# A change to a kernel

A Trainium2 kernel in Tile. Each change is traced through the code before it is run; then its result is given, and at the end why.

## The inputs

From the reference program:

~~~python
D_MODEL = 1024
BATCH = 1
SEQ = 256
DEPTH = 2
N_MIXERS = 2
N_META = 16
GDN_HEADS = 8
GDN_HEAD_DIM = 128
GDN_WIDTH = GDN_HEADS * GDN_HEAD_DIM
GDN_CONV = 4
CHUNK = 64
META_PAD = (-N_META) % CHUNK
SC_WIDTH = D_MODEL
SC_CONV = 3
D_FF = 2816
FFN_CONV = 3
N_LAYERS_A = (DEPTH + 1) // 2
N_LAYERS_B = DEPTH // 2
ALPHA = (2.0 * DEPTH) ** 0.25
BETA_INIT = (8.0 * DEPTH) ** -0.25
LN_EPS = 1e-5
RMS_EPS = 1e-6
L2_EPS = 1e-6
DEPTH_2 = 1
FOURIER_GROUPS = 4
FOURIER_WIDTH = D_MODEL // 2
FOURIER_GROUP_DIM = FOURIER_WIDTH // FOURIER_GROUPS
MLA_HEADS = 8
QK_NOPE_DIM = 64
QK_ROPE_DIM = 32
V_HEAD_DIM = (D_MODEL // 2) // MLA_HEADS
Q_LORA_RANK = 384
KV_LORA_RANK = 256
Q_BLOCK = 128
ROPE_THETA = 10000.0
NORM_EPS = 1e-6
N_ADA = 9
W_IN_COLS = FOURIER_WIDTH + Q_LORA_RANK + KV_LORA_RANK + QK_ROPE_DIM + 2 * D_MODEL
SPLIT_1 = FOURIER_WIDTH
SPLIT_2 = SPLIT_1 + Q_LORA_RANK
SPLIT_3 = SPLIT_2 + KV_LORA_RANK
SPLIT_4 = SPLIT_3 + QK_ROPE_DIM
_drawn_inputs = setup_inputs
def setup_inputs(seed=0):
    out = dict(first_inputs(seed))
    for name, value in second_inputs(seed + 1).items():
        if name != "x":
            out[name + "_2"] = value
    return out
def setup_inputs(seed=0):
    import zlib
    import numpy as np
    out = dict(_drawn_inputs(seed))
    spreads = {}
    factors = {'a_norm': 8.0,
     'ada_b_2': 4.644,
     'ffn1_norm_2': 8.0,
     'mix_norm_2': 8.0,
     'q_norm_2': 8.0,
     'w_q_up_2': 8.0,
     'kv_norm_2': 8.0,
     'w_kv_up_2': 4.573,
     'w_mla_out_2': 4.599,
     'ffn2_norm_2': 64.0,
     'final_norm_2': 8.847}
    for name, (base, spread) in spreads.items():
        noise = np.random.default_rng([zlib.crc32(name.encode()), seed]).standard_normal(out[name].shape)
        drawn = base * np.exp(spread * noise) if base else spread * noise
        out[name] = __import__('jax').numpy.asarray(drawn.astype(out[name].dtype))
    for name, factor in factors.items():
        out[name] = (out[name] * factor).astype(out[name].dtype)
    return out
~~~

## The kernel

This version passes the check below. Parts that the changes do not touch are left out, as marked.

~~~python
from contextlib import ExitStack, contextmanager
import numpy as np
import concourse.bass as bass
import concourse.tile as tile
from concourse import mybir
from concourse._compat import with_exitstack
F32 = mybir.dt.float32
F32R = mybir.dt.float32r
BF16 = mybir.dt.bfloat16
I32 = mybir.dt.int32
AF = mybir.ActivationFunctionType
ALU = mybir.AluOpType
# ... lines 13 to 15 left out
P = 128
D = 1024
KD = 8
# ... lines 19 to 21 left out
T = 272
H = 8
# ... lines 24 to 30 left out
OUTER = 4
LEAD = 6
NI = 17
def vec_layout():
    cols, at = {}, 0
    for name, n in (
        ("a_conv", 96), ("dtb", NI), ("a_log", NI), ("a_norm", 1),
# ... lines 38 to 40 left out
    ):
        cols[name] = (at, n)
        at += n
    return cols, at
VEC, NVEC = vec_layout()
CST = {n: (P * j, P) for j, n in enumerate(("ident", "ones", "triu", "same"))}
CST.update(pick=(4 * P, NI), head=(4 * P + NI, H), kind=(4 * P + NI + H, 2))
NCST = 4 * P + NI + H + 2
NDFT = 1280 + 3 + P
def constants():
# ... lines 51 to 57 left out
    cd = 2 * np.pi * (np.outer(i, i) % 128) / 128
    s = np.arange(256)
    cs = 2 * np.pi * (np.outer(s, s) % 256) / 256
    sc = 1.0 / np.sqrt(256.0 * 128.0)
    d1 = np.concatenate([np.cos(cd), np.sin(cd)], axis=1)
    d2 = np.stack([np.cos(cs) * sc, -np.sin(cs) * sc])
# ... lines 64 to 82 left out
    parts = [t[:n].reshape(-1, 16, P, P).transpose(0, 2, 1, 3).reshape(-1)]
    if n < mt * kt:
        parts.append(t[n:].transpose(1, 0, 2).reshape(-1))
    return np.concatenate(parts)
def colvec(a):
# ... lines 88 to 94 stand in the diff
    f32 = np.float32
    out = {}
    h = np.concatenate([i["meta"], i["x"][0]], axis=0)
    out["h0"] = np.ascontiguousarray(h.reshape(T, KD, P).transpose(2, 1, 0).reshape(P, KD * T))
    v = np.zeros((P, NVEC), f32)
    def put(name, a):
        v[:, VEC[name][0] : VEC[name][0] + VEC[name][1]] = a
    for n, s in (("a_conv", "a_conv"), ("b_conv", "b_conv"), ("f_conv", "ffn_conv"), ("a_norm", "a_norm"),
# ... lines 103 to 111 left out
    out["w_ba"] = wa[:, 4096:].reshape(KD, P, 16).transpose(1, 0, 2).reshape(P, 128)
    out["vec"] = v
    out["w_a"] = pack(wa[:, :4096], [{"q": 0, "k": 8, "v": 16, "z": 24}[x] + m for x, m in AIN], lead=OUTER)
    out["w_ao"] = pack(i["a_w_out"][0])
    out["w_b"] = pack(i["b_w_in"][0], BIN, lead=OUTER)
    out["w_bo"] = pack(i["b_w_out"][0])
    for l in range(2):
        out[f"w_up{l}"] = pack(i["ffn_w_up"][l], UPS, lead=OUTER)
        out[f"w_dn{l}"] = pack(i["ffn_w_down"][l])
    for n in (1, 2):
        out[f"w_gu{n}"] = pack(np.concatenate([i[f"ffn{n}_w_gate_2"][0], i[f"ffn{n}_w_up_2"][0]], axis=1), UPS, lead=OUTER)
        out[f"w_gd{n}"] = pack(i[f"ffn{n}_w_down_2"][0])
    wi = i["w_in_2"][0]
    out["w_ql"] = pack(wi[:, 512:1152], lead=OUTER)
    out["w_uf"] = pack(wi[:, :512])
    out["w_gl"] = pack(wi[:, 1184:])
# ... lines 128 to 130 left out
    out["w_kr"] = np.ascontiguousarray(kr.reshape(KD, P, 64).transpose(1, 0, 2).reshape(-1))
# ... lines 132 to 140 left out
    a = i["ada_w_2"][0].T.reshape(9, 4, 2, P, D).transpose(0, 1, 3, 2, 4)
    out["w_ada"] = np.ascontiguousarray(a).reshape(-1)
    out["c"] = np.ascontiguousarray(i["c_2"][0])
    out["pos"] = np.ascontiguousarray(i["positions_2"][0])
    out["cst"], out["join"], out["eye"], out["dft"] = constants()
    return {k: np.ascontiguousarray(x) for k, x in out.items()}
class Clock:
    ZERO, UNIT = 2000000, 1000
    def __init__(self, tc, t):
        self.tc, self.t, self.beside = tc, t, []
        self.early = 0.0
        self.set(t)
    def set(self, t):
        self.tc.cur_priority = self.ZERO + int(t * self.UNIT)
    def tick(self, us):
        self.t += us
        while self.beside and self.beside[0][0] <= self.t:
            self.t += self.beside.pop(0)[1]
        self.set(self.t)
    @contextmanager
    def at(self, t):
        self.set(t)
        yield
        self.set(self.t)
class Chain:
    def __init__(self, clock, t):
        self.clock, self.t = clock, t
    def __enter__(self):
        self.clock.set(self.t)
        return self
    def __exit__(self, *_):
        self.clock.beside.sort()
        self.clock.set(self.clock.t)
    def wait(self, us):
        self.t += us
        self.clock.set(self.t)
    def room(self, us):
        self.clock.beside.append((self.t, us))
class Stream:
    def __init__(self, clock, raw, hi, lo, ahead):
        self.clock, self.tc, self.nc = clock, clock.tc, clock.tc.nc
        self.raw, self.hi, self.lo, self.ahead = raw, hi, lo, ahead
        self.items, self.order, self.at, self.left = [], [], 0, []
    def add(self, ap, cols, widths, fns=None):
        assert sum(widths) == cols
        self.items.append([ap, cols, widths, fns or [None] * len(widths)])
    def matrix(self, ap, tiles, first=()):
        off, first = 0, list(first)
        while tiles:
            n = min(16, tiles)
            src = ap[off : off + P * P * n].rearrange("(p c) -> p c", p=P)
            if first:
                at = 0
                while at < 2048:
                    w = first.pop(0)
                    self.add(src[:, at : at + w], w, [w])
                    at += w
            else:
                self.add(src, P * n, [1024] * (n // 8) + ([n % 8 * P] if n % 8 else []))
            off += P * P * n
            tiles -= n
# ... lines 202 to 207 stand in the diff
            if extra:
                ap, fns = extra.pop(0)
                self.add(ap, 1024 * len(fns), [1024] * len(fns), fns)
    def finish(self):
        for i, (_, _, widths, fns) in enumerate(self.items):
            off = 0
            for w, fn in zip(widths, fns):
                self.order.append((i, off, w, fn))
                off += w
    def slice(self):
        nc, tc = self.nc, self.tc
# ... lines 219 to 225 stand in the diff
            self.clock.set(self.clock.t - self.ahead)
            n = self.at
            self.at += 1
            if fn is None:
                hi = self.hi.tile([P, 1024], F32R, tag="whi", name=f"whi{n}")
                lo = self.lo.tile([P, 1024], F32R, tag="wlo", name=f"wlo{n}")
                nc.scalar.activation(hi[:, :w], src, AF.Copy)
                nc.vector.tensor_tensor(lo[:, :w], src, hi[:, :w].bitcast(F32), ALU.subtract)
                self.clock.set(self.clock.t)
                return hi, lo, w
            fn(src)
            self.clock.set(self.clock.t)
# ... lines 238 to 243 left out
def program(ctx: ExitStack, tc, a, out, stop=None):
    nc = tc.nc
    V, S, G = nc.vector, nc.scalar, nc.gpsimd
    cp = ctx.enter_context(tc.tile_pool(name="cp", bufs=1))
    raw = ctx.enter_context(tc.tile_pool(name="raw", bufs=3))
    whi = ctx.enter_context(tc.tile_pool(name="whi", bufs=6))
    wlo = ctx.enter_context(tc.tile_pool(name="wlo", bufs=6))
# ... lines 251 to 261 left out
    def psum(**n):
        psum_now.close()
        banks.clear()
        for k, v in n.items():
            banks[k] = psum_now.enter_context(tc.tile_pool(name=uid("psp"), bufs=1, space=PSUM)), v
# ... lines 267 to 270 left out
    def ch_ps():
        return bank("cs")
    def tmp(tag, shape=(P, T), dt=F32, bufs=2):
        return tp.tile(list(shape), dt, tag=tag, name=uid(tag), bufs=bufs)
    clock = Clock(tc, 6.0)
    h0v = a["h0"].rearrange("p (k t) -> p k t", k=KD)
    cst = cp.tile([P, NCST], F32, name="cst")
    vec = cp.tile([P, NVEC], F32, name="vec")
    hb = cp.tile([P, KD, T], F32, name="hb")
    h = [hb[:, k, :] for k in range(KD)]
    def plane(tag, dt):
        return cp.tile([P, KD, T], dt, tag=tag, name=uid(tag))
# ... lines 283 to 285 left out
    rb_ = plane("rb", F32)
    r = [rb_[:, k, :] for k in range(KD)]
# ... lines 288 to 290 left out
    posi = cp.tile([P, 256], I32, name="posi")
    def C(name, lo=0, n=None):
        at, w = CST[name]
        return cst[:, at + lo : at + (w if n is None else lo + n)]
    def vc(name, j=0, n=1):
        at = VEC[name][0] + j
        return vec[:, at : at + n]
    def operand(s, c):
        return lambda k: (sets[s][0][:, k, c:], sets[s][1][:, k, c:])
    ident, ones = C("ident"), C("ones")
    st = Stream(clock, raw, whi, wlo, 9.0)
    acc, box = {}, {}
    def ada_part(j, m):
        def step(src):
            if "c" not in acc:
                acc["junk"] = adp.tile([P, 1024], F32, name="junk")
                acc["c"] = adp.tile([P, 1024], F32, name="crow")
                nc.sync.dma_start(acc["c"], c_d.rearrange("a b -> (a b)").partition_broadcast(P))
            V.scalar_tensor_tensor(acc["junk"], src, 1.0, acc["c"], ALU.mult, ALU.mult, accum_out=mod[:, 8 * j + m : 8 * j + m + 1])
            if m == 7:
                dst = mod[:, 8 * j : 8 * j + 8]
                V.tensor_tensor(dst, dst, vc("ada_b", 8 * j, 8), ALU.add)
                if j in (2, 8):
                    V.tensor_scalar(dst, dst, 0.5, None, ALU.mult)
# ... lines 315 to 349 stand in the diff
    c_d = dr.tile([8, P], F32, name="c_d")
    def first(t, dst, src):
# ... lines 352 to 364 stand in the diff
        S.activation(hi, src, AF.Copy)
        V.tensor_tensor(lo, src, hi.bitcast(F32), ALU.subtract)
    def split_by(src, g, hi, lo):
        S.activation(hi, src, AF.Copy, scale=g)
        V.scalar_tensor_tensor(lo, src, g, hi.bitcast(F32), ALU.mult, ALU.subtract)
    def mm3(ps, w, x, first, last):
        (wh, wl), (xh, xl) = w, x
        nc.tensor.matmul(ps, wh, xh, start=first, stop=False)
        nc.tensor.matmul(ps, wh, xl, start=False, stop=False)
        nc.tensor.matmul(ps, wl, xh, start=False, stop=last)
        clock.tick(3 * xh.shape[-1] / 2400)
    def mm4(chain, ps, x, y, first=True, last=True):
        nc.tensor.matmul(ps, x, y, start=first, stop=last)
        chain.room(max(x.shape[-1], y.shape[-1]) / 600)
    def mm9(chain, ps, w, x, first, last):
        (wh, wl), (xh, xl) = w, x
        nc.tensor.matmul(ps, wh, xh, start=first, stop=False)
        nc.tensor.matmul(ps, wh, xl, start=False, stop=False)
        nc.tensor.matmul(ps, wl, xh, start=False, stop=last)
        chain.room(3 * xh.shape[-1] / 2400)
    def turn(chain, ps, x, by=None):
        nc.tensor.transpose(ps, x, ident if by is None else by)
        chain.room(0.21 if by is None else 0.06)
    def project(ms, kt, x, evac, outer=0, before=None):
        ms = list(ms)
        n = {}
        if outer:
            pss = [mm_ps() for _ in range(outer)]
            for k in range(kt):
                if before:
                    before(k)
                for m in range(outer):
                    xk = x(ms[m])(k)
                    n[m] = xk[0].shape[-1]
                    mm3(pss[m][:, : n[m]], st.take(), xk, k == 0, k == kt - 1)
            for m in range(outer):
                with clock.at(clock.t - clock.early):
                    evac(ms[m], pss[m][:, : n[m]])
        for m in ms[outer:]:
            ps = mm_ps()
            xm = x(m)
            for k in range(kt):
                xk = xm(k)
                mm3(ps[:, : xk[0].shape[-1]], st.take(), xk, k == 0, k == kt - 1)
            with clock.at(clock.t - clock.early):
                evac(m, ps[:, : xk[0].shape[-1]])
    def roots_next(x):
        S.activation(tmp("early", (P, 1)), x[:, 0:1], AF.Abs_reciprocal_sqrt, scale=0.0, bias=eps6)
    def rsqrt_wide(y, x, scale, eps, w, e=0.0):
        t = tmp("nt", bufs=1)[:, : y.shape[-1]]
        S.activation(y, x, AF.Abs_reciprocal_sqrt, scale=scale, bias=eps)
# ... lines 416 to 419 left out
    def rsqrt_mean(y, ps, n, ps2=None):
# ... lines 421 to 425 left out
    class Layer:
        def __init__(self, c, j, root=False):
            self.c, self.n, self.j = c, T - c, j
            gb = vc("gb", 16 * j, 16).rearrange("p (k x) -> p k x", x=2)
            if root:
                both, gb = gb, tmp("gb4", (P, 8, 4), bufs=1)
                G.memset(gb, 0.0)
# ... lines 433 to 436 left out
            split(gb, *(x[:, :, c - gb.shape[-1] : c] for x in sets[0]))
        def gain(self, k):
            return vc("gb", 16 * self.j + 2 * k)
        def bias(self, k):
            return vc("gb", 16 * self.j + 2 * k + 1)
# ... lines 442 to 480 left out
        def finish(self, after=1.6):
            c, n = self.c, self.n
            with Chain(clock, clock.t + after) as ch:
                pa, pb = ch_ps()[:, :n], ch_ps()[:, :n]
                mm4(ch, pa, ones, self.sum[:, c:], True, False)
                mm4(ch, pb, ones, self.sq[:, c:], True, False)
                mm4(ch, pa, ones, r[7][:, c:], False, True)
                mm4(ch, pb, ones, self.last[:, c:], False, True)
                ch.wait(1.8)
                w, q = tmp("nv", bufs=1)[:, c:], tmp("nq", bufs=1)[:, c:]
                S.activation(q, pa, AF.Square, scale=0.5**0.5 / D)
                V.scalar_tensor_tensor(w, pb, -0.5 / D, q, ALU.mult, ALU.add)
                self.rstd = tmp("rstd", bufs=1)[:, c:]
                rsqrt_wide(self.rstd, w, -2.0, eps5, lambda: w, -0.5 * LN_EPS)
                self.nmr = q
                V.scalar_tensor_tensor(q, pa, -1.0 / D, self.rstd, ALU.mult, ALU.mult)
# ... lines 497 to 514 left out
        def project(self, mt, cols, evac):
            self.finish()
            self.apply()
            def ev(m, ps):
                x, b = self.behind(ps)
                evac(m, x[:, cols(m) - self.c :], b)
            x = operand(0, self.c - 2)
            project(range(OUTER), KD, lambda m: x, ev, outer=OUTER)
            project(range(OUTER, LEAD), KD, lambda m: x, ev)
            project(range(LEAD, mt), KD, lambda m: operand(1, cols(m)), evac)
# ... lines 525 to 529 left out
    def conv(x, c0, width, t0, taps, dst):
        n = T - t0
        o = t0 - c0
        S.activation(dst[:, t0:], x[:, o : o + n], AF.Copy, scale=taps(width - 1))
        for j in range(1, width):
            lo = max(t0, c0 + j)
            V.scalar_tensor_tensor(dst[:, lo:], x[:, lo - c0 - j : T - c0 - j], taps(width - 1 - j), dst[:, lo:], ALU.mult, ALU.add)
# ... lines 537 to 550 left out
    hset = operand(0, 0)
    for k in range(KD):
        split(h[k], *hset(k))
    with tc.tile_pool(name="gp", bufs=1) as gp:
        psum(cs=3, es=1, ss=1, ps=3)
# ... lines 556 to 565 left out
        def col(x, i, n=1):
            return x[:, i : i + n]
# ... lines 568 to 576 left out
        qb = gp.tile([P, H, T], F32, name="qb")
        qT = [qb[:, i, :] for i in range(H)]
        q0 = qb[:, :, 0:16]
        zs = r
        beta, gg, t1, t2, t3, poly = sm("beta"), sm("gg"), sm("t1"), sm("t2"), sm("t3"), sm("poly")
        gt, eg, ekd, egt, nea = sm("gt"), sm("eg"), sm("ekd"), sm("egt"), sm("nea")
        rk, rkb, rkd, rq, ms, sc = sm("rk"), sm("rkb"), sm("rkd"), sm("rq"), sm("ms"), sm("sc")
        gts = gp.tile([16, T], F32, name="gts")
        g0 = gp.tile([16, H, 16], F32, name="g0")
        v0 = gp.tile([P, H, 16], F32, name="v0")
# ... lines 587 to 600 left out
        S.activation(ident_b, ident, AF.Copy)
        S.activation(pick, C("pick")[: 3 * NI], AF.Copy)
        S.activation(pick_n, C("pick")[: 3 * NI], AF.Copy, scale=-1.0)
# ... lines 604 to 608 left out
        def rows(ch, x):
            t = tmp("pt3", (P, NI))
            V.tensor_copy(col(pb, 0, NI), x)
            V.tensor_tensor(t, x, col(pb, 0, NI), ALU.subtract)
            V.tensor_copy(col(pb, NI, NI), t)
            V.tensor_tensor(col(pb, 2 * NI, NI), t, col(pb, NI, NI), ALU.subtract)
            ps = ch_ps()
            nc.tensor.matmul(ps[: 3 * NI, :P], pb, ident_b, start=True, stop=True)
            y = gp.tile([3 * NI, P], BF16, tag="rows", name=uid("rows"), bufs=2)
            S.activation(y, ps[: 3 * NI, :P], AF.Copy)
            return y
        def spread(ps, w, x, first=True, last=True):
            nc.tensor.matmul(ps, w, x, start=first, stop=last)
        def wide(x, i):
            return col(x, i).to_broadcast([3 * NI, P])
        def gates(ch, pg):
            V.tensor_copy(gts, pg[:16, :T])
            V.tensor_tensor(g0, gts[:, 0:16].unsqueeze(1).to_broadcast([16, H, 16]),
                            C("head")[:16].unsqueeze(2).to_broadcast([16, H, 16]), ALU.mult)
            ch.wait(0.5)
# ... lines 629 to 633 left out
            S.activation(t1, pv[:, 0], AF.Exp, scale=-1.0)
            V.tensor_scalar(t1, t1, 1.0, None, ALU.add)
            V.reciprocal(beta, t1)
            V.tensor_tensor(t1, pv[:, 1], vc("dtb", 0, NI), ALU.add)
            V.scalar_tensor_tensor(t2, t1, -1.0, t1, ALU.mult, ALU.max)
            S.activation(t2, t2, AF.Exp, scale=-1.0)
            S.activation(nea, vc("a_log", 0, NI), AF.Exp)
# ... lines 641 to 643 left out
            V.tensor_tensor(t3, t2, t2, ALU.mult)
            V.tensor_scalar(poly, t3, 1.0 / 17, None, ALU.mult)
            for n in (15, 13, 11, 9, 7, 5, 3):
                V.scalar_tensor_tensor(poly, poly, 1.0 / n, t3, ALU.add, ALU.mult)
            V.scalar_tensor_tensor(poly, poly, 1.0, t2, ALU.add, ALU.mult)
# ... lines 649 to 655 stand in the diff
                mm4(ch, col(pc, at + 16), first, col(gg, 16))
            V.tensor_copy(gt, col(pc, 0, NI))
            y = rows(ch, gt)
            V.tensor_tensor(ekd, col(pc, NI, NI), gt, ALU.subtract)
            V.tensor_scalar(ekd, ekd, 0.0, None, ALU.min)
            S.activation(ekd, ekd, AF.Exp)
            S.activation(eg, gt, AF.Exp)
            S.activation(egt, col(pc, NI, NI), AF.Exp)
            em = i17(big("em"))
            pass
            for g in groups + [[16]]:
                ch.wait(0.1)
                ps = ch_ps()
                for j, i in enumerate(g):
                    spread(ps[:, sl(j)], wide(pick, i), y, True, False)
                    spread(ps[:, sl(j)], y, wide(pick_n, i), False, False)
# ... lines 672 to 681 stand in the diff
            ch.wait(0.6)
            for c in range(2):
                mm4(ch, col(ps, 8 * c + i), q[:, wins[c] : wins[c] + P], ones[:, 0:1])
        def roots(ch, dst, src, ss):
            S.activation(sq0, src, AF.Square)
            mm4(ch, col(ss, 16), flat(sq0), ones[:, 0:1])
            V.tensor_scalar(t1, col(ss, 0, NI), EPS, None, ALU.add)
            rsqrt_small(dst, t1, t2)
        pss = bank("ss")
        psq = pss[:, 32:]
        def ev_k(i, ps):
# ... lines 693 to 718 stand in the diff
            V.tensor_copy(k0t, hb[:, :, 0:16])
            roots(ch, rk, k0t, pss)
            V.tensor_tensor(t1, rk, beta, ALU.mult)
            V.tensor_tensor(rkb, t1, eg, ALU.mult)
            V.tensor_tensor(rkd, rk, ekd, ALU.mult)
            nmat = set1(0)
            ch.wait(3.6)
            y = rows(ch, t1)
            for g in groups + [[16]]:
                ps = ch_ps()
                for j, i in enumerate(g):
                    spread(ps[:, sl(j)], wide(pick, i), y)
                n = len(g)
                bm = y4("bm")
                V.tensor_tensor(flat(bm[:, :n]), ps[:, : n * P], flat(em[:, g[0] : g[-1] + 1, :]), ALU.mult)
# ... lines 734 to 737 left out
                for j, i in enumerate(g):
                    V.scalar_tensor_tensor(nmat[:, i, :], ps[:, sl(j)], col(rk, i), bm[:, j, :], ALU.mult, ALU.mult)
                ch.wait(2.0)
# ... lines 741 to 748 left out
            G.memset(nb[:, 1], 0.0)
# ... lines 750 to 753 left out
            G.memset(dm, 0.0)
            G.memset(fm, 0.0)
            ch.wait(5.0)
# ... lines 757 to 761 left out
            ch.wait(8.0)
# ... lines 763 to 766 left out
            for src, dst, n in ((x_d, dm, 16), (xt_d, fm, NI)):
                xv = src[: 8 * n].rearrange("(i b) (j t) -> b j i t", b=8, t=16)
                for b in range(8):
                    dma(dst[16 * b : 16 * b + 16, :n, 16 * b : 16 * b + 16], xv[b])
            ch.wait(5.5)
            here = join.unsqueeze(1).to_broadcast([P, 4, P])
            ys = {}
            for g in range(4):
# ... lines 775 to 779 left out
                S.activation(flat(ys[g]), ps, AF.Copy, scale=-1.0)
                ch.wait(0.9)
            for g in range(4):
# ... lines 783 to 786 left out
                ch.wait(0.9)
            for g in range(4):
# ... lines 789 to 791 left out
                S.activation(flat(fm[:, 4 * g : 4 * g + 4, :]), ps, AF.Copy)
# ... lines 793 to 798 left out
            for q in (1, 3):
                S.activation(y[quad(q)], ps[quad(q)], AF.Copy, scale=-1.0)
            ch.wait(1.5)
# ... lines 802 to 810 left out
            S.activation(dm[quad(1), :16, quad(0)], pd[quad(1)].rearrange("p (i t) -> p i t", i=16), AF.Copy)
            ch.wait(1.5)
            lo, up = slice(0, 64), slice(64, P)
            ys = {}
            for g in range(2):
# ... lines 816 to 819 left out
                S.activation(flat(ys[g])[up], ps[up], AF.Copy, scale=-1.0)
                ch.wait(0.9)
            for g in range(2):
                ps = ch_ps()
                for j in range(8):
                    mm4(ch, ps[lo, 64 * j : 64 * j + 64], flat(ys[g])[up, 64 * j : 64 * j + 64], fm[up, 8 * g + j, up])
# ... lines 826 to 832 stand in the diff
            vT = tmp("cc")
            conv_silu(ps, 16 + i, vT)
            with Chain(clock, clock.t + 3.0) as ch:
                S.activation(v0[:, i, :], vT[:, 0:16], AF.Copy)
                ps = bank("es")
                for c in range(2):
                    turn(ch, ps[:, sl(c)], vT[:, wins[c] : wins[c] + P])
                    S.activation(vb[:, 8 * c + i, :], ps[:, sl(c)], AF.Copy, scale=col(beta, 8 * c + i))
                if i == 7:
# ... lines 842 to 848 stand in the diff
                for c in range(2):
                    mm4(ch, ps[:, sl(c)], kT[i][:, tok(8 * c)], qT[i][:, tok(8 * c)])
                which = [(c, 8 * c + i) for c in range(2)]
                if i == 7:
                    mm4(ch, ps[:, sl(2)], k0, q0)
                    which.append((2, 16))
                for c, j in which:
                    V.scalar_tensor_tensor(em[:, j, :], ps[:, sl(c)], col(rk, j), em[:, j, :], ALU.mult, ALU.mult)
        evs.update(v=ev_v, q=ev_q)
        tiles = AIN[8:]
        take([x for x in tiles if x in tiles[:tiles.index(("q",7))+1]])
        def states(ch):
            on = set1(0)
            roots(ch, rq, q0, psq)
            V.tensor_scalar(rq, rq, float(P**-0.5), None, ALU.mult)
            def scales(x):
# ... lines 865 to 868 left out
                V.tensor_tensor(sc[:, x], t2[:, x], rq[:, x], ALU.mult)
# ... lines 870 to 873 left out
            S.activation(u, ps[:, sl(0)], AF.Copy)
            turn(ch, ps[:, sl(1)], k0)
            S.activation(k, ps[:, sl(1)], AF.Copy, scale=col(rkd, 16))
# ... lines 877 to 884 left out
            mm4(ch, po[:, sl(0)], em[:, 16, :], u)
            V.tensor_copy(on[:, 16, :], po[:, sl(0)])
            S.activation(tmp("jk", (P, P)), on[:, 16, :], AF.Square, accum_out=col(ms, 16))
            for g in groups[:2]:
# ... lines 889 to 891 left out
                for j, i in enumerate(g):
                    S.activation(kd1[:, i, :], pk[:, sl(j)], AF.Copy, scale=col(rkd, i))
                ch.wait(1.0)
            for c in range(2):
                xs, vns = [], []
                for g in groups[2 * c : 2 * c + 2]:
# ... lines 898 to 901 left out
                    for j, i in enumerate(g):
                        V.scalar_tensor_tensor(x[:, j, :], pv[:, sl(j)], col(rkb, i), vb[:, i, :], ALU.mult, ALU.subtract)
                    xs.append(x)
                    ch.wait(1.0)
                for g, x in zip(groups[2 * c : 2 * c + 2], xs):
# ... lines 907 to 910 left out
                    S.activation(flat(vn), pv, AF.Copy, scale=-1.0)
                    vns.append(vn)
                    ch.wait(1.0)
                for g in groups[2 * c : 2 * c + 2]:
                    pq = ch_ps()
                    for j, i in enumerate(g):
                        mm4(ch, pq[:, sl(j)], qT[i % 8][:, tok(i)], s1[:, i % 8, :])
                    for j, i in enumerate(g):
                        S.activation(on[:, i, :], pq[:, sl(j)], AF.Copy, scale=col(eg, i))
                if c == 0:
                    for g, vn in zip(groups[:2], vns):
# ... lines 922 to 924 left out
                        for j, i in enumerate(g):
                            V.scalar_tensor_tensor(s1[:, i, :], s1[:, i, :], col(egt, i), pt[:, sl(j)], ALU.mult, ALU.add)
                        ch.wait(1.0)
                for g, vn in zip(groups[2 * c : 2 * c + 2], vns):
                    po = ch_ps()
                    for j, i in enumerate(g):
                        mm4(ch, po[:, sl(j)], em[:, i, :], vn[:, j, :])
                    ch.wait(1.0)
                    ov = flat(on[:, g[0] : g[-1] + 1, :])
                    V.tensor_tensor(ov, ov, po, ALU.add)
                    for i in g:
                        S.activation(tmp("jk", (P, P)), on[:, i, :], AF.Square, accum_out=col(ms, i))
# ... lines 937 to 943 stand in the diff
        take(tiles[tiles.index(("q",7))+1:])
        os = [gp.tile([P, 8, T], F32R, name=f"o{x}", tag="big", bufs=4) for x in "hl"]
        def head(i):
# ... lines 947 to 968 stand in the diff
        norm = Layer(10, 0)
        project(range(8), KD, lambda m: (lambda k: (os[0][:, k, 10:], os[1][:, k, 10:])), norm)
    clock.early = 0.0
    sets[1] = operands(1)
    psum(cs=2, ps=6)
# ... lines 974 to 977 left out
    def hidden(pool):
        hi = pool.tile([P, KF, T], F32R, name="hidh")
        lo = pool.tile([P, KF, T], F32R, name="hidl")
        return lambda c: (lambda k: (hi[:, k, c:], lo[:, k, c:]))
    def conv_ffn(l, norm):
        u0 = norm.c
        g0 = u0 + 2
        with tc.tile_pool(name="fp", bufs=1) as fp:
            hid = hidden(fp)(g0)
            box = {}
            def ev(m, x, b=None):
                j = m // 2
                if m % 2 == 0:
                    taps = [vc("f_conv", 66 * l + 22 * i + j) for i in range(3)]
                    cv = box["s"] = tmp("cv")
                    conv(x, u0, 3, g0, lambda i: taps[i], cv)
                    if b is None:
                        S.activation(cv[:, g0:], cv[:, g0:], AF.Silu)
                    else:
# ... lines 997 to 999 left out
                        S.activation(cv[:, g0:], cv[:, g0:], AF.Silu, bias=s)
# ... lines 1001 to 1003 left out
                split(f[:, g0:], *hid(j))
            norm.project(2 * KF, lambda m: g0 if m % 2 else u0, ev)
            nxt = Layer(g0, 2 * l + 1, l == 1)
            project(range(KD), KF, lambda m: hid, nxt)
# ... lines 1008 to 1012 left out
    with tc.tile_pool(name="bp", bufs=1) as bp:
        bs = [bp.tile([P, KD, T], F32R, name=f"b{x}") for x in "hl"]
        box = {}
        def ev_b(m, x, b=None):
            j = m // 3
            if m % 3 == 0:
                box["c"] = tmp("cc")
                if b is None:
                    S.activation(box["c"][:, 12:], x, AF.Copy)
                else:
                    S.activation(box["c"][:, 12:], x, AF.Identity, bias=b)
            elif m % 3 == 1:
                cx = tmp("f")
                plus(cx[:, 12:], x, b, box["c"][:, 12:])
                box["u"] = tmp("cv")
                conv(cx[:, 12:], 12, 3, 14, lambda i: vc("b_conv", 8 * i + j), box["u"])
            else:
                u = box["u"][:, 14:]
                plus(u, x, b, u)
                split(u, *(y[:, j, 14:] for y in bs))
        norm.project(24, lambda m: 14 if m % 3 == 2 else 12, ev_b)
        norm = Layer(14, 2)
        project(range(8), KD, lambda m: (lambda k: tuple(y[:, k, 14:] for y in bs)), norm)
# ... lines 1036 to 1038 left out
    last = conv_ffn(1, norm)
    Z = 16
    N = T - Z
    def scale(j, k):
        return mod[:, 8 * j + k : 8 * j + k + 1]
    class Root:
        def __init__(self, s, j):
            self.s, self.j, self.sq = s, j, None
            if j is not None:
                self.shift = tmp("shc", (P, 8, 2), bufs=1)
                G.memset(self.shift, 0.0)
                V.tensor_copy(self.shift[:, :, 0:1], mod[:, 8 * j : 8 * j + 8].unsqueeze(2))
                split(self.shift, *(x[:, :, Z - 2 : Z] for x in sets[s]))
        def gain(self, k):
            return scale(self.j + 1, k)
        def add(self, k):
            x = h[k][:, Z:]
            q = tmp("sqt")[:, Z:]
            if self.j is None:
# ... lines 1058 to 1061 left out
                S.activation(r[k][:, Z:], x, AF.Copy, scale=vc("nf", k))
            else:
                split_by(x, self.gain(k), *operand(self.s, Z)(k))
                S.activation(q, x, AF.Square)
            self.square(k, q)
        def square(self, k, q):
            if k == 0:
                self.sq = tmp("nsq", bufs=1)[:, Z:]
                self.first = q
            elif k == 1:
                V.tensor_tensor(self.sq, self.first, q, ALU.add)
            elif k < 7:
# ... lines 1074 to 1080 stand in the diff
                    for pb in pbs:
                        mm4(ch, pb, ones, x, x is self.sq, x is self.last)
                ch.wait(1.0)
                self.rstd = tmp("nsum", bufs=1)[:, Z:]
                rsqrt_mean(self.rstd, pbs[0], D, pbs[-1])
        def operand(self):
            return operand(self.s, Z - 2)
        def behind(self, ps):
            x = tmp("fx", bufs=3)[:, Z:]
# ... lines 1090 to 1093 left out
        def project(self, ms, evac, outer=0):
            x = self.operand()
            project(ms, KD, lambda m: x, lambda m, ps: evac(m, *self.behind(ps)), outer=outer)
    def gated_sum(g, nrm):
        def ev(m, ps):
            x = h[m][:, Z:]
            V.scalar_tensor_tensor(x, ps, scale(g, m), x, ALU.mult, ALU.add)
# ... lines 1101 to 1104 left out
    def swiglu(nrm, j, nxt, first):
        with tc.tile_pool(name="fp", bufs=1) as fp:
            hid = hidden(fp)(Z)
            box = {}
            def ev(m, x, s):
                if m % 2 == 0:
                    box["s"] = tmp("cv")[:, Z:]
                    S.activation(box["s"], x, AF.Silu, bias=s)
                    return
                f = tmp("f")[:, Z:]
                V.scalar_tensor_tensor(f, x, s, box["s"], ALU.add, ALU.mult)
                split(f, *hid(m // 2))
            n = first(ev)
            nrm.project(range(n, 2 * KF), ev, outer=0 if n else OUTER)
            nxt = nxt()
# ... lines 1120 to 1126 stand in the diff
            if k % 2 == 0:
                last.normal(k)
            q = tmp("sqt")[:, Z:]
            S.activation(q, h[k][:, Z:], AF.Square)
            root.square(k, q)
    root.finish(0.0)
    with clock.at(clock.t + 2.0):
        for k in range(KD):
            split_by(h[k][:, Z:], root.gain(k), *operand(1, Z)(k))
# ... lines 1136 to 1138 left out
    def first_tiles(evac):
        def ev(m, ps):
            x = tmp("fx", bufs=3)[:, Z:]
            gb = tmp("gb3", (P, 3), bufs=4)
            V.tensor_copy(gb, ps[:, 0:3])
            V.tensor_tensor(x, ps[:, 4:], last.rstd, ALU.mult)
            V.scalar_tensor_tensor(x, last.nmr, gb[:, 0:1], x, ALU.mult, ALU.add)
            V.scalar_tensor_tensor(x, x, gb[:, 1:2], root.rstd, ALU.add, ALU.mult)
            evac(m, x, gb[:, 2:3])
        x = operand(0, Z - 4)
        project(range(OUTER), KD, lambda m: x, ev, outer=OUTER)
        project(range(OUTER, LEAD), KD, lambda m: x, ev)
# ... lines 1151 to 1156 left out
    def tables(src):
        split(src[:, :1280], *df)
# ... lines 1159 to 1161 left out
        V.tensor_copy(ang, posi)
# ... lines 1163 to 1183 left out
    with tc.tile_pool(name="mp", bufs=1) as mp, ExitStack() as part:
# ... lines 1185 to 1187 left out
        def pair(name, shape, tag=None, bufs=1):
            return [xp.tile(list(shape), F32R, tag=(tag or name) + x, name=f"{name}{x}", bufs=bufs) for x in "hl"]
        qT, kT = t8("qTm", "qT"), t8("kTm", "kT")
        vp = xp.tile([P, 2, 8, P], F32, name="vp")
        G.memset(vp, 0.0)
# ... lines 1193 to 1199 left out
        def ev_lat(m, x, s):
            with clock.at(clock.t):
                y = tmp("f")[:, Z:]
                S.activation(y, x, AF.Identity, bias=s)
                split_by(y, vc("qn", m) if m < 3 else vc("kvn", m - 3), *(z[:, m, :] for z in lat))
# ... lines 1205 to 1208 left out
        def lat_norm(ch, m, nf, dst):
            ps = ch_ps()[:, :N]
            mm4(ch, ps, ones, lsq[m])
            rsqrt_mean(dst, ps, nf)
        root.project(range(5), ev_lat, outer=OUTER)
        wk = st.slice()
        x = root.operand()
        ps = mm_ps()
        for k in range(KD):
            mm3(ps[:64, : N + 2], [w[:, 64 * k : 64 * k + 64] for w in wk[:2]], x(k), k == 0, k == KD - 1)
        krp = xp.tile([64, N], F32, name="krp")
        with clock.at(clock.t):
# ... lines 1221 to 1227 left out
        with Chain(clock, clock.t + 2.0) as ch:
# ... lines 1229 to 1234 left out
            for w in range(2):
                mm4(ch, ps[:, w : w + 1], rk2[:, w * P : (w + 1) * P], ident[:, 0:1])
            V.tensor_copy(rkt, ps[:, 0:2])
            ps = ch_ps()
# ... lines 1239 to 1244 stand in the diff
        root.project(range(4), ev_u)
        def ev_q(m, ps):
            with clock.at(clock.t):
                V.tensor_tensor(qT[:, m, :], ps, tabq[:, m % 2], ALU.mult)
        def ev_k(m, ps):
            with clock.at(clock.t):
                V.tensor_tensor(kT[:64, 2 * m, :], ps[:64], rk2[:64], ALU.mult)
                V.tensor_tensor(kT[64:, 2 * m + 1, :], ps[64:], rk2[64:], ALU.mult)
        project(range(8), 3, lambda m: (lambda k: tuple(y[:, k, :] for y in lat)), ev_q)
        project(range(4), 2, lambda m: (lambda k: tuple(y[:, 3 + k, :] for y in lat)), ev_k)
        wv = st.slice()
        for w in range(2):
            ps = mm_ps()
            for k in range(2):
                mm3(ps, [y[:, 3 + k, w * P : (w + 1) * P] for y in lat], [y[:, 512 * k : 512 * k + 512] for y in wv[:2]], k == 0, k == 1)
            pv = ps.rearrange("p (j c) -> p j c", j=8)
            with clock.at(clock.t):
                for odd in range(2):
# ... lines 1263 to 1269 stand in the diff
            v = pair(uid("v"), (P, 2, 2, P), tag="v", bufs=2)
            for w in range(2):
                ps = bank("fs")
                mm9(ch, ps[:, :256], [y[:, g, w * P : (w + 1) * P] for y in uf], d1, True, True)
                x, y = (z[:, w].rearrange("p t c -> p (t c)") for z in v)
                S.activation(x, ps[:, :256], AF.Copy)
                V.tensor_tensor(y, ps[:, :256], x.bitcast(F32), ALU.subtract)
            ps = bank("fs")
# ... lines 1278 to 1281 left out
            S.activation(fT[0][:, g, :], ps[:, :256], AF.Copy)
            V.tensor_tensor(fT[1][:, g, :], ps[:, :256], fT[0][:, g, :].bitcast(F32), ALU.subtract)
        with Chain(clock, clock.t) as ch:
            for g in range(4):
                fourier(ch, g)
                ch.wait(8.0)
        prob, tr = {}, {}
        def scores(ch, hd):
            ps = ch_ps()
            for w in range(2):
                mm4(ch, ps[:, w * 256 : w * 256 + 256], qT[:, hd, w * P : (w + 1) * P], kT[:, hd, :])
# ... lines 1293 to 1310 left out
        def values(ch, j):
# ... lines 1312 to 1318 left out
            S.activation(oT[0][:, j, :], ps[:, :256], AF.Copy)
            V.tensor_tensor(oT[1][:, j, :], ps[:, :256], oT[0][:, j, :].bitcast(F32), ALU.subtract)
        with Chain(clock, clock.t + 1.0) as ch:
            for hd in range(8 + 2):
                if hd < 8:
                    scores(ch, hd)
                    ch.wait(1.5)
                if 0 <= hd - 1 < 8:
                    turned(ch, hd - 1)
                    ch.wait(1.5)
# ... lines 1329 to 1332 left out
        root.project(range(16), ev_g)
# ... lines 1334 to 1344 left out
        psum(cs=2, ps=6)
        yy = [t8(f"y{x}", tag, F32R) for x, tag in zip("hl", ("qT", "kT"))]
        for m in range(KD):
            pa, pb = mm_ps(), mm_ps()
            for ps, o in ((pa, fT), (pb, oT)):
                for k in range(4):
                    mm3(ps[:, :N], st.take(), [y[:, k, :] for y in o], k == 0, k == 3)
# ... lines 1352 to 1357 left out
        rb_ = plane("rb", F32)
# ... lines 1359 to 1395 left out
~~~

## The check

Each version is built for the chip and then run in the instruction-level simulator with its race detector on. The run must end, and the outputs must be finite and agree with the reference within bounds. A version can fail by a data race, a semaphore race, a deadlock, NaN or inf, wrong values, a read of memory that it has not written, or a refusal by the build. The simulator fills memory that was never written with NaN and refuses most reads of bytes that still belong to an earlier tile. Tile gives a tile its slot at its first write; tiles of one tag take their slots in the order in which the code first writes them, while other ready work may be reordered; a deadlock over slots is found when the kernel is built. The race detector takes semaphore waits and drains, with what follows from them, as order. Queue order serves between TensorE's matmuls and transposes, except in the row-tile case below; on another engine it does not order a compute instruction's write after an earlier compute instruction's read, whatever the distance. It also counts as data races, when nothing orders them, two engines on one PSUM bank and 32-partition quadrant, reads included; two matmuls from different row tiles of one tiling mode into one bank and quadrant; and two Pool instructions in which different Q7 cores both read or both write the same 16 partitions, the cores being counted from each operand's start partition. A wait on an engine's compute instruction covers its earlier compute instructions. Most reads of SBUF or PSUM bytes last written under another tensor's name are refused, padding included.

## Change 1, to the kernel above

~~~diff
--- before.py
+++ after.py
@@ -88,7 +88,7 @@
     a = np.asarray(a)
     return a.reshape(-1, P).T
 AIN = [(x[0], int(x[1])) for x in "k0 k1 k2 k3 k4 k5 k6 k7 "
-       "v0 v1 v2 v3 v4 v5 v6 v7 q0 z0 q1 z1 q2 q3 q4 q5 q6 q7 z2 z3 z4 z5 z6 z7".split()]
+       "v0 v1 v2 v3 v4 v5 v6 v7 q0 q1 q2 q3 q4 q5 q6 q7 z0 z1 z2 z3 z4 z5 z6 z7".split()]
 UPS = [x for m in range(KF) for x in (m, KF + m)]
 BIN = [x for m in range(KD) for x in (8 + m, 16 + m, m)]
 def layout(i):
@@ -202,6 +202,7 @@
     def spread(self, at, step, extra):
         tail = self.items[at:]
         del self.items[at:]
+        extra = list(extra)
         while tail or extra:
             self.items += tail[:step]
             del tail[:step]
@@ -219,7 +220,7 @@
         while True:
             item, off, w, fn = self.order[self.at]
             if off == 0:
-                self.clock.set(item / 1000 - 1000.0)
+                self.clock.set(item / 500 - 1000.0 if item < 10 else (item + 10) / 1000 - 1000.0)
                 self.cur = self.raw.tile([P, 2048], F32, tag="raw", name=f"raw{item}")
                 nc.sync.dma_start(self.cur[:, : self.items[item][1]], self.items[item][0])
             src = self.cur[:, off : off + w]
@@ -315,35 +316,34 @@
                 elif j in (1, 4, 7):
                     V.scalar_tensor_tensor(dst, dst, 1.0, vc({1: "n1", 4: "nm", 7: "n2"}[j], 0, 8), ALU.add, ALU.mult)
         return step
-    def ada(*js):
-        return [(a["w_ada"][(4 * j + q) * P * 2048 : (4 * j + q + 1) * P * 2048].rearrange("(p c) -> p c", p=P),
-                 [ada_part(j, 2 * q), ada_part(j, 2 * q + 1)]) for j in js for q in range(4)]
-    def beside(name, tiles, step=0, js=(), skip=2):
+    rows_left = [(a["w_ada"][(4 * j + q) * P * 2048 : (4 * j + q + 1) * P * 2048].rearrange("(p c) -> p c", p=P),
+                  [ada_part(j, 2 * q), ada_part(j, 2 * q + 1)]) for j in range(9) for q in range(4)]
+    def beside(name, tiles, rows, step, skip):
         n = len(st.items)
         st.matrix(a[name], tiles)
-        if js:
-            st.spread(n + skip, step, ada(*js))
+        st.spread(n + skip, step, rows_left[:rows])
+        del rows_left[:rows]
     st.matrix(a["w_a"], 256, first=(512, 512, 512, 512, 1024, 1024))
     st.matrix(a["w_ao"], 64)
-    beside("w_up0", 352, 5, (0,), 4)
-    beside("w_dn0", 176, 1, (1, 2))
-    st.matrix(a["w_b"], 192)
+    beside("w_up0", 352, 4, 4, 5)
+    beside("w_dn0", 176, 6, 1, 3)
+    beside("w_b", 192, 2, 5, 3)
     st.matrix(a["w_bo"], 64)
-    beside("w_up1", 352, 5, (3,), 4)
-    beside("w_dn1", 176, 1, (4, 5))
-    beside("w_gu1", 352, 5, (6,), 4)
+    beside("w_up1", 352, 4, 4, 5)
+    beside("w_dn1", 176, 6, 1, 3)
+    beside("w_gu1", 352, 4, 5, 4)
     st.items.insert(len(st.items) - 6, [a["dft"], NDFT, [NDFT], [lambda src: box["dft"](src)]])
-    beside("w_gd1", 176, 2, (7,), 1)
+    beside("w_gd1", 176, 4, 2, 1)
     st.matrix(a["w_ql"], 40)
     st.add(a["w_kr"].rearrange("(p c) -> p c", p=P), 512, [512])
     st.matrix(a["w_uf"], 32)
     st.matrix(a["w_qu"], 24)
     st.matrix(a["w_ku"], 8)
     st.add(a["w_vu"].rearrange("(p c) -> p c", p=P), 1024, [1024])
-    st.matrix(a["w_gl"], 128)
+    beside("w_gl", 128, 2, 3, 2)
     st.matrix(a["w_y"], 64)
     st.matrix(a["w_o"], 64)
-    beside("w_gu2", 352, 5, (8,), 4)
+    beside("w_gu2", 352, len(rows_left), 4, 4)
     st.matrix(a["w_gd2"], 176)
     st.finish()
     c8, c8e = tmp("c8", (8, P), bufs=1), tmp("c8e", (8, P), bufs=1)
@@ -352,13 +352,13 @@
         with clock.at(t - 1000.0):
             nc.sync.dma_start(dst, src)
     wba = tmp("wba", (P, P), bufs=1)
-    first(-0.0009, wba, a["w_ba"])
-    for k, n in ((0, 1), (1, 1), (2, 2), (4, 2), (6, 2)):
-        first(-0.0005, hb[:, k : k + n, :], h0v[:, k : k + n, :])
-    first(0.0015, cst, a["cst"])
-    first(0.0025, vec, a["vec"])
-    first(0.0035, c8, a["c"].rearrange("(a b) -> a b", b=P))
-    first(0.0045, posi, a["pos"].partition_broadcast(P))
+    first(-0.019, wba, a["w_ba"])
+    for k, n, t in ((0, 1, -0.010), (1, 1, -0.008), (2, 2, 0.001), (4, 2, 0.001), (6, 2, 0.003)):
+        first(t, hb[:, k : k + n, :], h0v[:, k : k + n, :])
+    first(0.005, cst, a["cst"])
+    first(0.007, vec, a["vec"])
+    first(0.010, c8, a["c"].rearrange("(a b) -> a b", b=P))
+    first(0.014, posi, a["pos"].partition_broadcast(P))
     G.memset(eps6, EPS)
     G.memset(eps5, LN_EPS)
     def split(src, hi, lo):
@@ -649,7 +649,7 @@
             V.tensor_scalar(t1, t1, 0.0, None, ALU.max)
             V.scalar_tensor_tensor(t1, poly, 2.0, t1, ALU.mult, ALU.add)
             V.scalar_tensor_tensor(gg, t1, -1.0, nea, ALU.mult, ALU.mult)
-            ch.wait(1.0)
+            ch.wait(3.0)
             pc = ch_ps()
             for at, whole, first in ((0, C("triu"), triu0), (NI, ones, C("same"))):
                 mm4(ch, col(pc, at, 16), whole, col(gg, 0, 16))
@@ -672,10 +672,13 @@
                     spread(ps[:, sl(j)], ident_b, neg0_b if i == 16 else neg_b, False, True)
                 S.activation(flat(em[:, g[0] : g[-1] + 1, :]), ps[:, : P * len(g)], AF.Exp)
             return em
-        def conv_silu(ps, m, dst):
-            cv = tmp("cv")
-            conv(ps, 0, 4, 0, lambda j: vc("a_conv", 24 * j + m), cv)
-            S.activation(dst, cv, AF.Silu)
+        def conv_silu(ps, m, dst, c=0):
+            x, cv = tmp("fx", bufs=3), tmp("cv")
+            S.activation(x[:, c:], ps, AF.Copy)
+            V.tensor_scalar(cv[:, c:], x[:, c:], vc("a_conv", 72 + m), None, ALU.mult)
+            for j in range(1, 4):
+                V.scalar_tensor_tensor(cv[:, c + j :], x[:, c : T - j], vc("a_conv", 24 * (3 - j) + m), cv[:, c + j :], ALU.mult, ALU.add)
+            S.activation(dst[:, c:], cv[:, c:], AF.Silu)
         def sums(ch, src, ps, i):
             q = tmp("sqt")
             S.activation(q, src, AF.Square)
@@ -693,26 +696,29 @@
             conv_silu(ps, 8 + i, kT[i])
             with Chain(clock, clock.t + 2.4) as ch:
                 sums(ch, kT[i], pss, i)
-        clock.early = 6.0
+        clock.early = 8.0
         kinds[:] = ["ps", "ps", "ps", "es"]
         split(wba, *wbs)
         wb = [x.rearrange("p (k c) -> p k c", k=KD) for x in wbs]
         pg = ch_ps()
-        for k in range(KD):
+        def gate_rows(k):
             mm3(pg[:16, :T], [x[:, k, :] for x in wb], hset(k), k == 0, k == KD - 1)
-        with Chain(clock, clock.t) as ch:
-            em = gates(ch, pg)
         S.activation(c8e, c8, AF.Exp, scale=-1.0)
         V.tensor_scalar(c8e, c8e, 1.0, None, ALU.add)
         V.reciprocal(c8e, c8e)
         V.tensor_tensor(c8, c8, c8e, ALU.mult)
         dma(c_d, c8)
-        project(range(OUTER), KD, lambda m: hset, ev_k, outer=OUTER)
+        project(range(OUTER), KD, lambda m: hset, ev_k, outer=OUTER, before=gate_rows)
+        with Chain(clock, clock.t + 2.0) as ch:
+            em = gates(ch, pg)
         def ev_z(i, ps):
-            S.activation(zs[i], ps, AF.Silu)
+            S.activation(zs[i][:, 10:], ps, AF.Silu)
         evs = {"k": ev_k, "z": ev_z}
+        cols = {"z": 10, "q": 6}
+        G.memset(qb[:, :, 0:6], 0.0)
+        G.memset(rb_[:, :, 0:10], 0.0)
         def take(tiles):
-            project(tiles, KD, lambda m: hset, lambda m, ps: evs[m[0]](m[1], ps))
+            project(tiles, KD, lambda m: operand(0, cols.get(m[0], 0)), lambda m, ps: evs[m[0]](m[1], ps))
         take(AIN[OUTER:8])
         kinds[:] = ["ps"]
         def inverses(ch):
@@ -826,7 +832,7 @@
                 V.tensor_copy(fm[lo, 8 * g : 8 * g + 8, up], ps[lo].rearrange("p (j t) -> p j t", j=8))
                 ch.wait(0.9)
             return fm
-        with Chain(clock, clock.t) as ch:
+        with Chain(clock, clock.t + 2.0) as ch:
             fm = inverses(ch)
         vb = i17(big("vb"))
         def ev_v(i, ps):
@@ -842,7 +848,7 @@
                     turn(ch, ps[:, sl(2)], flat(v0))
                     S.activation(vb[:, 16, :], ps[:, sl(2)], AF.Copy, scale=col(beta, 16))
         def ev_q(i, ps):
-            conv_silu(ps, i, qT[i])
+            conv_silu(ps, i, qT[i], 6)
             with Chain(clock, clock.t + 3.0) as ch:
                 sums(ch, qT[i], psq, i)
                 ps = bank("es")
@@ -937,7 +943,7 @@
                     if c == 1:
                         scales(slice(0, 12) if g[0] == 8 else slice(12, NI))
             return on
-        with Chain(clock, clock.t + 5.0) as ch:
+        with Chain(clock, clock.t + 3.0) as ch:
             on = states(ch)
         nc.sync.dma_start(hb[:, 0:4, :], h0v[:, 0:4, :])
         nc.sync.dma_start(hb[:, 4:8, :], h0v[:, 4:8, :])
@@ -947,22 +953,19 @@
             ps = ch_ps()
             for c in range(2):
                 j = 8 * c + i
-                if c < 2:
-                    S.activation(on[:, j, :], on[:, j, :], AF.Copy, scale=col(sc, j))
-                else:
-                    V.tensor_scalar(on[:, j, :], on[:, j, :], col(sc, j), None, ALU.mult)
+                S.activation(on[:, j, :], on[:, j, :], AF.Copy, scale=col(sc, j))
                 nc.tensor.transpose(ps[:, sl(c)], on[:, j, :], ident)
             f = tmp("f")[:, 16:]
             V.scalar_tensor_tensor(f, ps[:, : 2 * P], vc("a_norm"), zs[i][:, 16:], ALU.mult, ALU.mult)
             split(f, *(x[:, i, 16:] for x in os))
         for i in range(H):
-            with clock.at(clock.t - 10.0 + i):
+            with clock.at(clock.t - 14.0 + i):
                 head(i)
         ps = ch_ps()[:, :P].rearrange("p (i t) -> p i t", i=H)
         V.tensor_scalar(on[:, 16, :], on[:, 16, :], col(sc, 16), None, ALU.mult)
         nc.tensor.transpose(flat(ps), on[:, 16, :], ident)
         for x in (slice(0, 4), slice(4, 7), slice(7, 8)):
-            with clock.at(clock.t - 10.0):
+            with clock.at(clock.t - 14.0):
                 V.scalar_tensor_tensor(sq0[:, x], ps[:, x], vc("a_norm"), rb_[:, x, 0:16], ALU.mult, ALU.mult)
                 split(sq0[:, x], *(y[:, x, 0:16] for y in os))
         psum(cs=3, ps=5)
@@ -1074,7 +1077,7 @@
                 V.tensor_tensor(self.sq, self.sq, q, ALU.add)
             else:
                 self.last = q
-        def finish(self, after=1.6):
+        def finish(self, after=2.4):
             with Chain(clock, clock.t + after) as ch:
                 pbs = [ch_ps()[:, :N] for _ in range(1 if self.j is not None else 2)]
                 for x in (self.sq, self.last):
@@ -1120,7 +1123,7 @@
             project(range(KD), KF, lambda m: hid, gated_sum(j + 2, nxt))
             nxt.finish()
         return nxt
-    last.finish(0.0)
+    last.finish(1.6)
     root = Root(1, 0)
     with clock.at(clock.t - 8.0):
         for k in range(KD):
@@ -1239,6 +1242,7 @@
             mm4(ch, ps[:, :N], sel, krp)
             S.activation(kT[64:, 0::2, :], ps[64:, :N].unsqueeze(1).to_broadcast([64, 4, N]), AF.Copy)
             S.activation(kT[:64, 1::2, :], ps[:64, :N].unsqueeze(1).to_broadcast([64, 4, N]), AF.Copy)
+        psum(cs=3, fs=1, ps=4)
         def ev_u(m, x, s):
             S.activation(uf[0][:, m, :], x, AF.Identity, bias=s)
             V.scalar_tensor_tensor(uf[1][:, m, :], x, s, uf[0][:, m, :].bitcast(F32), ALU.add, ALU.subtract)
@@ -1263,7 +1267,6 @@
                     S.activation(vp[:, w, odd::2, 64 * odd : 64 * odd + 64], pv[:, odd::2, :], AF.Copy, scale=rkt[:, w : w + 1])
         part.close()
         xp = part.enter_context(tc.tile_pool(name="qp", bufs=1))
-        psum(cs=3, fs=1, ps=4)
         fT = uf
         d1 = [y[:, 0:256] for y in df]
         def fourier(ch, g):
~~~

### Trace

1. Hunks, in order.
- `AIN`: the z tiles move after the q tiles; this touches `w_a` packing and the `take` order.
- `spread`: copies `extra`.
- `slice`: DMA priority of raw items.
- `rows_left`/`beside`: 36 ada rows redistributed over nine weight streams; touches `mod`, `raw`.
- `first(...)`: DMA priorities for `wba`, `hb`, `cst`, `vec`, `c8`, `posi`.
- `gates`: `ch.wait(3.0)`.
- `conv_silu`: PSUM copied to tag `fx`, then the convolution in SBUF, with start column `c`.
- Gate matmuls into `pg` interleaved through `before`; `gates` follows; z starts at column 10, q at column 6; two Pool memsets.
- Chain start times; `head` loses a dead branch; `finish` delays.
- `psum(cs=3, fs=1, ps=4)` moves ahead of `ev_u`.

2. `AIN`. `pack(wa[:, :4096], [... for x, m in AIN], lead=OUTER)` and `tiles = AIN[8:]` read the same list, so packed order and consumed order agree. The length is 8+8+8+8 = 32. `tiles.index(("q",7))` is now 15, so the first `take` does v0..v7, q0..q7 and the second z0..z7. Are all z present before use? `head(i)` is emitted after the second `take`, so yes.

3. Ada rows: does any reader of `mod` precede its writer in program order? Counts: up0 4, dn0 6, b 2, up1 4, dn1 6, gu1 4, gd1 4, gl 2, sum 32; `len(rows_left)` is then 4, total 36. Cumulative: 4, 10, 12, 16, 22, 26, 30, 32, 36. Part j is complete at row 4(j+1).
- `Root(1, 0)` follows w_dn1 and needs j=0,1, that is 8 rows; 22 are placed.
- The gate j=2 in w_gd1 needs 12.
- The mixer root (j=3, gain 4) needs 20, available before w_gd1.
- The gate j=5 during w_o needs 24; 26 by gu1.
- The last root, around w_o, needs j=6 and 7, rows up to index 31. w_gl carries indices 30 and 31.
- The gate j=8 in w_gd2 needs 36, finished with gu2.

4. Placement inside a stream matters, since an extra after the last weight item runs only at the next `take`. w_gl has 8 items; skip 2 leaves 6; step 3 gives extras after 3 and 6 of them. Row 31 is the second, after the last weight item, so it runs at the first w_y slice, still before w_o; row 32 goes to gu2 and belongs to j=8. gu1: 22 items, skip 4, tail 18, step 5: extras after 5, 10, 15, 18; the last is row 25 (j=6), needed much later. gu2's four rows come after 4, 8, 12 and 16 of 18 tail items, inside the stream. dn0 and dn1 have 11 items, skip 3, tail 8, six extras at step 1. The `dft` insert at `len(st.items) - 6` sees the same 26 items of gu1 as before, in the same arrangement. `rows_left[:rows]` is a slice copy, so `del rows_left[:rows]` harms nothing. `ada_part` needs `c_d` and `acc["c"]`; the names resolve when the closure runs, after `c_d = dr.tile` and `dma(c_d, c8)`.

5. DMA priorities. Items 0..9 get 2·item, item 10 gets 20, later ones item+10: monotone. `cst` at 5 and `vec` at 7 lie near raw items 3 (6) and 4 (8). Could the three raw slots trap `vec` behind an item? Item 3 needs item 0's `whi`/`wlo` split, which needs neither `cst` nor `vec`. The first six slices (four of 512, two of 1024) fit the six `whi` slots. Later items need matmuls on `hset`, which depend on `hb`, at priorities at most 3. No cycle closes through `posi` or `c8`.

6. `conv_silu`. For q, `operand(0, 6)` gives width 272-6 = 266, and `x[:, 6:]` is 266. Trip j=1: `x[:, 6:271]` is 265 wide, `cv[:, 7:]` 265. Trip j=3: `x[:, 6:269]` and `cv[:, 9:]`, both 263. Taps: `72 + m` for shift 0, then 48, 24, 0 plus m; the old code used `taps(width - 1 - j)`, the same. Columns 0..5 of `x` and `cv` are unwritten; are they read? The copy, the shifts and the Silu all begin at `c` or later, so no NaN enters. Operands: ScalarE reads PSUM and writes SBUF, VectorE then works on SBUF fp32; the Trainium skill's PSUM page allows ScalarE reads of PSUM. Tag `fx` already has `bufs=3` and shape (P, T) through `tmp`; whether `tp` spans both phases rests on unprinted lines, but `tmp` always uses that one pool.

7. Who writes `qT` columns 0..5 before `sums` squares all 272? `G.memset(qb[:, :, 0:6], 0.0)` precedes `take`, under the name `qb`, the tile `qT` views; Tile orders Pool before ACT. q at 6..8 lacks full history, exact from 9. The outputs consumed start at 10 (`Layer(10, 0)`, `os[0][:, k, 10:]`), so this is enough. Zero q rows: `roots` adds `EPS` before the root, so `rq` is finite. `on` rows become zero; the RMS scale's lines are partly left out, but the previous form also had to handle small squares, and nothing printed divides by q.

8. z: `zs[i][:, 10:]` takes a 262-wide PSUM result from `operand(0, 10)`. `rb_[:, x, 0:16]` is read in the meta head: 0..9 come from `G.memset(rb_[:, :, 0:10], 0.0)`, 10..15 from `ev_z`. `zs = r` views this same `rb_`. Reads at `16:` are covered. The two memsets write different tiles from start partition 0 each, so each Q7 core keeps its own partitions.

9. Gate matmuls. `project(..., before=gate_rows)` calls `before(k)` for k = 0..7, start at k=0 and stop at k=7, each once. `pg` sits in a `cs` bank; the four accumulators use three `ps` and one `es`. Do open groups share a bank and clear bits? The skill's PSUM page limits `first_mm` clearing to one bank; these are five separate tiles, each a padded bank. `ev_k` evacuations emitted before `gates` use `pss` and no `ch_ps`; `gates` reads `pg` afterwards, so `pg` is not recycled before that read. `em` is bound before `inverses` and `ev_q`. `kT` overlays `hb` (`V.tensor_copy(k0t, hb[:, :, 0:16])`), while `gate_rows` reads `sets[0]`, so overwriting `hb` is harmless to it.

10. `psum` move. Before it, the Chain's last reads of its `ps` are the two `kT` activations, emitted already; no printed PSUM handle crosses. The sum is 3+1+4 = 8 banks. `ev_u`, `ev_q`, `ev_k` and the v projection hold at most a few `ps` tiles in turn; `fourier` still finds `fs`, since no other `psum` call follows before it.

11. `head`: `c < 2` was always true for `range(2)`, so the instructions are equal. The remaining times alter priority only; program order stays a valid serial order for every tag, so a slot cycle has no start.

12. Weighing. No step leaves a fault. The riskiest new accesses are the column-trimmed q and z reads, closed by the memsets of `qb[:, :, 0:6]` and `rb_[:, :, 0:10]`; the next is row 31 of the ada stream, closed by its place after w_gl's last weight item, before w_o. Remaining doubt lies in scheduler effects and unprinted pools. The forecast is a pass.

Verdict before the run: it passes the check (chance of passing: 86 in 100).

### Result

The version passed the check.

## Why change 1 passed

A near version read memory that it had not written, or went out of bounds:

~~~text
RuntimeError: Attempt to read data for sbuf tensor mod_82 (id: 16) accessed memory that's uninitialized
~~~

From that version to this one:

~~~diff
--- before.py
+++ after.py
@@ -341,5 +341,5 @@
     st.matrix(a["w_ku"], 8)
     st.add(a["w_vu"].rearrange("(p c) -> p c", p=P), 1024, [1024])
-    st.matrix(a["w_gl"], 128)
+    beside("w_gl", 128, 2, 3, 2)
     st.matrix(a["w_y"], 64)
     st.matrix(a["w_o"], 64)
~~~

The easiest place to break is the spreading of the 36 rows of `rows_left`. Each row fills two columns of `mod`, and each must run before the first read of those columns.

The counts are 4, 6, 2, 4, 6, 4 and 4 through `w_gd1`, or 30 rows. `gain` returns `scale(self.j + 1, k)`, so the last root, with shift part 6, needs part 7 while `w_o` runs: rows 28 to 31. Rows 30 and 31 are not placed by then.

`beside("w_gl", 128, 2, 3, 2)` places 30 and 31. Of its eight weight items, two are skipped; row 30 follows the fifth and row 31 the eighth, so part 7 is complete at the first `w_y` slice, before `w_o`. Rows 32 to 35 belong to part 8, read only in `w_gd2`.

The near version has `st.matrix(a["w_gl"], 128)`, the only differing line. `len(rows_left)` is then 6, so rows 30 and 31 move into `w_gu2`, after the read. The refused tensor `mod_82` matches; the columns are likely `mod[:, 60:64]`, which the message does not name. The rule against reading unwritten memory comes from the check and the message; the need for rows 30 and 31 follows from `gain` and the order of the streams, while the calls that use the last root lie in left-out lines.

On a chip. No chip run of this version is shown, and a pass in the simulator leaves that open.

The trace in hindsight. The forecast was right. Steps 3 and 4 decided it: the recount gives 32 rows through `w_gl` and 4 left for `w_gu2`, and row 31 after the last weight item of `w_gl`, as stated.

Step 12 ranked the trimmed q and z columns first and row 31 next; the near version's run shows row 30 and 31 to be a real exposure. Step 9 on `kT` overlaying `hb`, step 6 on the pool of `fx`, and step 7 on the RMS scale rested partly on left-out lines. Step 11's freedom from a slot cycle was a general argument. The pass settles these doubts for the build and the simulator.

To carry over. When deferred work is redistributed over weight streams, total the rows placed before each consumer and place the last needed row by its position inside the stream. A gain taken from part j+1 sets the deadline one part later than the shift.
